# A change to a kernel

A Trainium2 kernel in raw Bass. Each change is traced through the code before it is run; then its result is given, and at the end why.

## The inputs

From the reference program:

~~~python
D_MODEL = 1024
BATCH = 1
SEQ = 256
DEPTH = 2
CHUNK = 64
Q_BLOCK = 128
N_A_LAYERS = (DEPTH + 1) // 2
N_B_LAYERS = DEPTH - N_A_LAYERS
A_HEADS = 16
A_HEAD_DIM = D_MODEL // A_HEADS
B_HEADS = 16
NOPE_DIM = 64
ROPE_DIM = 32
V_DIM = 64
Q_RANK = 768
KV_RANK = 256
ROPE_THETA = 10000.0
N_EXPERTS = 16
N_GROUPS = 4
EXPERTS_PER_GROUP = N_EXPERTS // N_GROUPS
GROUP_SCORE_TOP = 2
TOP_K = 2
D_EXPERT = 512
EPS = 1e-6
DEPTH_2 = 4
N_MIXERS = 3
N_RET = (DEPTH_2 + 2) // 3
N_MOBA = (DEPTH_2 + 1) // 3
N_DIFF = DEPTH_2 // 3
RET_HEADS = 4
RET_DK = D_MODEL // RET_HEADS
RET_DV = 2 * RET_DK
RET_CHUNK = 128
ROPE_BASE = 10000.0
ATTN_HEADS = 16
HEAD_DIM = D_MODEL // ATTN_HEADS
MOBA_BLOCK = 256
MOBA_TOPK = 3
MOBA_Q_CHUNK = 16
DIFF_HEADS = ATTN_HEADS // 2
DIFF_V_DIM = 2 * HEAD_DIM
ATTN_Q_BLOCK = 128
REL_BUCKETS = 32
REL_MAX_EXACT = REL_BUCKETS // 2
REL_MAX_DISTANCE = 1024
D_FF = 4 * D_MODEL
NEG = -1e30
_drawn_inputs = setup_inputs
def setup_inputs(seed=0):
    out = dict(first_inputs(seed))
    for name, value in second_inputs(seed + 1).items():
        if name != "x":
            out[name + "_2"] = value
    return out
def setup_inputs(seed=0):
    import zlib
    import numpy as np
    out = dict(_drawn_inputs(seed))
    spreads = {}
    factors = {'b_norm_g': 8.0,
     'b_q_norm_g': 8.0,
     'moba_q_norm_2': 8.0,
     'moba_k_norm_2': 8.0,
     'diff_q_norm_2': 8.0,
     'diff_k_norm_2': 8.0,
     'diff_subln_2': 22.395}
    for name, (base, spread) in spreads.items():
        noise = np.random.default_rng([zlib.crc32(name.encode()), seed]).standard_normal(out[name].shape)
        drawn = base * np.exp(spread * noise) if base else spread * noise
        out[name] = __import__('jax').numpy.asarray(drawn.astype(out[name].dtype))
    for name, factor in factors.items():
        out[name] = (out[name] * factor).astype(out[name].dtype)
    return out
~~~

## The kernel

This version passes the check below. Parts that the changes do not touch are left out, as marked.

~~~python
from contextlib import ExitStack
import numpy as np
import concourse.bass as bass
from concourse import mybir
F32 = mybir.dt.float32
F32R = mybir.dt.float32r
I32 = mybir.dt.int32
ALU = mybir.AluOpType
ACT = mybir.ActivationFunctionType
X = mybir.AxisListType.X
P = 128
S = 256
TB = S // P
D = 1024
KD = D // P
# ... lines 16 to 35 left out
PIECE = 2048
# ... lines 37 to 50 left out
def shape_constants():
# ... lines 52 to 57 left out
    ident = np.eye(P, dtype=f)
# ... lines 59 to 75 left out
    return {
        "squares": np.concatenate([ident, upto], 1),
# ... lines 78 to 89 left out
class Plan:
# ... lines 91 to 95 left out
    def take(self, what, k=1):
        at = self.n.get(what, 0)
        self.n[what] = at + k
        return at
    def fills(self, k):
        return [Use(self.take("use"), fill=self.take("fill")) for _ in range(k)]
    def chunk(self, *what, size=PIECE):
        self.streamed.append(what)
        self.sizes += [size, size]
        return self.take("chunk")
    def proj(self, *what, size=PIECE):
        return Use(self.take("use"), chunk=self.chunk(*what, size=size))
    def mods(self, k):
        return [(self.take("mod"), use) for use in self.fills(k)]
    def stat(self, cols, length):
        self.stats.append((cols, 1.0 / length))
        return self.take("stat")
class Phase:
    pass
def norm_plan(p, after, late=False, held=False, both=False):
    n = Phase()
    n.after, n.late = after, late
    n.stat = p.stat(TB, D)
    if late and not both:
# ... lines 120 to 127 stand in the diff
    a = Phase()
    a.packed, a.ahead = packed, 2 if held else 4
    a.gate = None
    a.k = list(k)
    a.kq, a.scores = p.fills(2), p.fills(3)
    a.kq, a.scores = a.kq + p.fills(2), a.scores + p.fills(5)
    a.unit = p.take("unit", 2 * HEADS // 4)
    if held:
        a.gate = p.fills(1)[0]
    a.oT = p.fills(2)
    a.high = p.take("high", 2)
    a.wo = [p.chunk("rows", wo, j) for j in range(2)]
    a.update = p.take("update")
    return a
def experts_plan(p, layer, nth, order):
    m = Phase()
    m.nth, m.order = nth, order
    m.norm = norm_plan(p, p.n["update"], late=True, held=True, both=True)
    m.router, m.ranks = p.fills(2)
    m.gather = p.fills(KD // 2)
    m.places = p.fills(1)[0]
    m.unit_use = [Use(p.take("use")) for _ in range(UNITS)]
    m.first = p.take("gated", UNITS)
    m.acts = nth * UNITS
    m.halves, m.evals = {}, {}
    m.gate, m.up, m.down, m.units, m.starts, m.ends, m.needs, m.takes = [], [], [], [], [], [], [], []
    def is_heavy(at):
        return at < EXPERTS and order[at] >= LIGHT * PER_GROUP
    taken = p.n.get("take", 0)
    filled = [0, 0]
    for at, e in enumerate(order):
# ... lines 159 to 162 left out
        if not is_heavy(at):
            m.up.append(p.chunk("expert", "exp_w_up", layer, g, j))
        if at:
            m.down.append(p.chunk("expert", "exp_w_down", layer, order[at - 1] // PER_GROUP, order[at - 1] % PER_GROUP))
        if is_heavy(at):
            m.up.append(p.chunk("expert", "exp_w_up", layer, g, j))
# ... lines 169 to 176 left out
    p.n["take"] = taken
    m.down.append(p.chunk("expert", "exp_w_down", layer, order[-1] // PER_GROUP, order[-1] % PER_GROUP))
    m.runs = [at for at in range(EXPERTS) if is_heavy(at) and m.ends[at]]
    m.added = p.take("added", 2 if len(m.runs) > 1 else 0)
    m.highs = p.take("y_high", LIGHT + 2)
    m.scatter = p.fills(TB)
    m.update = p.take("update")
    return m
def mlp_plan(p, layer):
    m = Phase()
    m.rel = None
    m.norm = norm_plan(p, p.n["update"], late=True)
    m.first, m.ready = p.take("gated", FF_PARTS), p.take("ready", FF_PARTS)
    m.up, m.down = [], []
    for j in range(FF_PARTS):
        if layer == 0 and j == 2:
            m.rel = p.fills(1)[0]
        m.up.append(p.proj("cols", "w_up_2", layer, j))
# ... lines 195 to 197 left out
    m.update = p.take("update")
    return m
def retention_plan(p, j):
    r = Phase()
    r.norm = norm_plan(p, p.n["update"], late=True)
    r.proj = [p.proj("cols" if c < 4 else "tok", "ret_w_in_2", j, c) for c in range(RET_IN // 512)]
    r.scores = p.fills(RH)
    r.head = p.take("head", RH)
    r.stat = [p.stat(TB, RDV) for _ in range(RH)]
    r.oT = p.fills(4)
    r.high = p.take("high", 4)
    r.wo = [p.chunk("rows", ("ret_w_out_2", j), c) for c in range(RH * RDV // 512)]
    r.update = p.take("update")
    return r
def softmax_layer_plan(p, name, diff):
    a = Phase()
    a.norm = norm_plan(p, p.n["update"], late=True)
    a.proj = [p.proj("tok", name + "_w_in_2", 0, c) for c in range(6)]
    a.qk_stat = [p.stat(TB * HEADS, HD) for _ in range(2)]
    a.qk_normed = p.take("qk_normed", 2)
# ... lines 218 to 223 left out
def make_plan():
    p = Plan()
    p.n["update"] = 0
    p.columns = p.fills(1)[0]
    p.take("mod", FIRST_MODS)
    p.a_norm = norm_plan(p, 0)
    p.f_logit = p.fills(1)[0]
# ... lines 231 to 246 left out
    lt.after = p.n["update"]
    lt.stat, lt.scaled, lt.high = p.stat(TB, D), p.take("scaled"), p.take("high", 4)
# ... lines 249 to 284 left out
def build(nc, w, table, out, rel_scratch):
    plan = make_plan()
    ctx = ExitStack()
    with ctx:
        def sb(name, shape, dt=F32):
            return ctx.enter_context(nc.sbuf_tensor(name, shape, dt))
        def sem(name):
            return ctx.enter_context(nc.semaphore(name))
# ... lines 293 to 296 left out
        hT_high = sb("hT_high", [P, KD, S], F32R)
        hT_low = sb("hT_low", [P, KD, S], F32R)
# ... lines 299 to 340 left out
        ident, upto_m = squares[:, 0:P], squares[:, P:2 * P]
# ... lines 342 to 376 left out
        for_kv = hT_high, hT_low
# ... lines 378 to 391 left out
        win_high = rounded[:, 4096:7168].rearrange("p (k t) -> p k t", k=KD)
        win_low = rounded[:, 7168:10240].rearrange("p (k t) -> p k t", k=KD)
# ... lines 394 to 403 left out
        y_heavy = ([hT_high[:, 4 * i:4 * i + 4, :] for i in range(2)], [hT_low[:, 4 * i:4 * i + 4, :] for i in range(2)])
# ... lines 405 to 423 left out
        A_G, KV_G, B_G, FFN_G, N1_G, N2_G, C_IN, BQ_G, LAT_G = 0, 8, 16, 24, 40, 72, 104, 112, 118
        MOD_B = P
        MOD = {0: 0, "kv": 48, 1: 64}
        SH1, SC1, G1, SH2, SC2, G2 = (k * KD for k in range(6))
        pairs = [ctx.enter_context(nc.psum_tensor(f"pair{i}", [P, 1024], F32)) for i in range(2)]
# ... lines 429 to 434 stand in the diff
        c_loaded = sem("c_loaded")
        const_loaded = sem("const_loaded")
        later_loaded = sem("later_loaded")
        x_loaded = sem("x_loaded")
        raw_loaded = [[sem(f"raw_loaded{i}_{q}") for q in range(2)] for i in range(RAW)]
# ... lines 440 to 465 left out
        updated = sem("updated")
# ... lines 467 to 495 left out
        max_ready = sem("max_ready")
        probs_ready = sem("probs_ready")
        pT_done = sem("pT_done")
        pT_ready = sem("pT_ready")
        pv_done = sem("pv_done")
# ... lines 501 to 506 stand in the diff
        b_modulated = sem("b_modulated")
        queries_ready = sem("queries_ready")
        rope_keys_ready = sem("rope_keys_ready")
        r_pv_done = sem("r_pv_done")
        r_taken = sem("r_taken")
# ... lines 512 to 526 left out
        def wait_full(eng, use):
            if use.chunk is not None:
# ... lines 529 to 531 left out
        def wait_emptied(eng, use):
            eng.wait_ge(emptied[use.u % 2], use.u // 2 + 1)
# ... lines 534 to 538 left out
        def r_blocks(j):
            if j < 2:
                return hT_high[:, 4 * j:4 * j + 4, :], hT_low[:, 4 * j:4 * j + 4, :]
# ... lines 542 to 556 left out
        def window(k, w):
# ... lines 558 to 560 left out
            return hT_high[:, k, ws], hT_low[:, k, ws]
        def y_half(w):
            return Y[:, (w % 2) * D:(w % 2 + 1) * D]
# ... lines 564 to 578 left out
        def tokpair(ap):
            return ap.rearrange("p (b n) -> p b n", b=TB)
# ... lines 581 to 618 left out
        block = ctx.enter_context(nc.Block())
        @block.sync
        def _(sp):
# ... lines 622 to 641 left out
            def load(c, src, halves=(0, 1)):
                k = src.shape[1]
                for h in halves:
# ... lines 645 to 648 left out
                    kk, nn = part.shape[1], part.shape[2]
# ... lines 650 to 662 left out
            def load_experts(m):
                sp.wait_ge(updated, TB * m.norm.after)
# ... lines 665 to 684 left out
            for b in range(TB):
                sp.wait_ge(updated, TB * plan.mlp3.update + b + 1)
                sp.dma_start(out[0, b * P:(b + 1) * P, :], x[:, b, :]).then_inc(stored, 16)
            sp.wait_ge(stored, 16 * TB)
        @block.gpsimd
        def _(pool):
# ... lines 691 to 706 left out
            def columns(name, layer=None):
                m = w[name] if layer is None else w[name][layer]
# ... lines 709 to 726 left out
            inverse_rms(plan.moe0.norm.stat)
            wait_piece(pool, 2 * plan.moe0.up[LIGHT * PER_GROUP - 1] + 1)
# ... lines 729 to 731 left out
            pool.wait_ge(updated, TB * plan.latents.after)
# ... lines 733 to 739 left out
            inverse_rms(plan.moe1.norm.stat)
            wait_piece(pool, 2 * plan.moe1.up[13] + 1)
            load_mods(STAGES["moe1"])
            inverse_rms(plan.final_stat)
            pool.wait_ge(updated, TB * (plan.moe1.update + 1))
            pool.dma_start(decay_area, table["decay"]).then_inc(decay_loaded, 16)
            for r in range(plan.final_stat + 1, len(plan.stats)):
                inverse_rms(r)
                if r == plan.mlp2.norm.stat:
                    pool.dma_start(decay_area, table["decay"]).then_inc(decay_loaded, 16)
        @block.tensor
        def _(pe):
            def high_piece(s, k, n):
                return w_high[:, s % HIGH, 0:k * n].rearrange("p (k n) -> p k n", k=k)
            def low_piece(s, k, n):
                return w_low[:, s % HIGH, 0:k * n].rearrange("p (k n) -> p k n", k=k)
            def wait_high(s, q=1):
# ... lines 757 to 775 stand in the diff
                                         start=False, stop=False)
                    wait_low(s)
                    for f in range(4):
                        for k in range(half):
                            kk = j * half + k
# ... lines 781 to 787 stand in the diff
                half = k_blocks // 2
                for j in range(2):
                    if j and other_half is not None:
                        wait_emptied(pe, other_half)
                    if ready is not None:
                        pe.wait_ge(latent_input, ready + j)
                    s = 2 * use.chunk + j
                    high, low = high_piece(s, half, n), low_piece(s, half, n)
                    first = (half + 1) // 2 if half > 1 else half
                    for b, k in [(b, k) for ks in (range(first), range(first, half)) for b in range(TB) for k in ks]:
                        bs = slice(b * P, (b + 1) * P)
                        if b == 0 and k == 0:
                            wait_high(s, 0 if half > 1 else 1)
# ... lines 801 to 806 stand in the diff
                    for b in range(TB):
                        for k in range(half):
                            kk = j * half + k
                            last = nc.tensor.matmul(ps[:, b, 0:n], in_high[:, k0 + kk, b * P:(b + 1) * P], low[:, k, :],
                                                    start=False, stop=(kk == k_blocks - 1))
                    last.then_inc(piece_done, 1)
            def thin_product(use, which, nth, other_half):
                wait_free(pe, use)
                for k in range(KD):
                    if k == KD // 2:
                        wait_emptied(pe, other_half)
                    both = thin_parts[:, which, k].rearrange("p i n -> p (i n)")
                    nc.tensor.matmul(pair(use)[0:32, 0:S], both, hT_high[:, k, :], start=(k == 0), stop=False)
                    last = nc.tensor.matmul(pair(use)[0:16, 0:S], thin_high[:, which, k, :], hT_low[:, k, :],
                                            start=False, stop=(k == KD - 1))
                last.then_inc(thin_summed, 1)
                pe.wait_ge(thin_copied, nth + 1)
                for b in range(TB):
                    ps, tokens = pair(use)[:, 512 + b * 16:512 + (b + 1) * 16], thin_sums[:, b * P:(b + 1) * P]
                    nc.tensor.matmul(ps, tokens, ident[0:32, 0:16], start=True, stop=False)
                    last = nc.tensor.matmul(ps, tokens, ident[0:32, 16:32], start=False, stop=True)
                last.then_inc(fill_done, 1)
            def shift_product(m):
                for k in range(KD):
                    at = MOD[m.nth] + SH2 + k
                    shift = mod[:, at:at + 1].to_broadcast([P, P])
                    nc.tensor.matmul(Y[:, 1536:1536 + EXPERTS], shift, thin_high[:, 1, k, :].bitcast(F32), start=(k == 0), stop=False)
                    last = nc.tensor.matmul(Y[:, 1536:1536 + EXPERTS], shift, thin_low[:, 1, k, :].bitcast(F32),
                                            start=False, stop=(k == KD - 1))
# ... lines 836 to 848 left out
            def down_product(c, high_in, low_in, first, last_one, between=None):
                for j in range(2):
                    if j and between is not None:
                        between()
                    s = 2 * c + j
                    high, low = high_piece(s, 2, D), low_piece(s, 2, D)
                    wait_high(s)
                    if last_one and j == 1:
                        wait_low(s)
                        for b in range(TB):
                            bs = slice(b * P, (b + 1) * P)
                            for n in range(2):
                                y, ns = y_sum[:, b, n * 512:(n + 1) * 512], slice(n * 512, (n + 1) * 512)
                                for k in range(2):
                                    hi_in, lo_in = high_in[:, 2 + k, bs], low_in[:, 2 + k, bs]
                                    nc.tensor.matmul(y, hi_in, high[:, k, ns], start=False, stop=False)
                                    nc.tensor.matmul(y, lo_in, high[:, k, ns], start=False, stop=False)
# ... lines 866 to 868 left out
                    for b in range(TB):
                        for n in range(2):
                            y, ns = y_sum[:, b, n * 512:(n + 1) * 512], slice(n * 512, (n + 1) * 512)
                            for k in range(2):
                                kk = 2 * j + k
                                nc.tensor.matmul(y, high_in[:, kk, b * P:(b + 1) * P], high[:, k, ns],
                                                 start=(first and kk == 0), stop=False)
                                nc.tensor.matmul(y, low_in[:, kk, b * P:(b + 1) * P], high[:, k, ns],
                                                 start=False, stop=False)
                    wait_low(s)
                    for b in range(TB):
                        for n in range(2):
                            y, ns = y_sum[:, b, n * 512:(n + 1) * 512], slice(n * 512, (n + 1) * 512)
                            for k in range(2):
                                kk = 2 * j + k
                                last = nc.tensor.matmul(y, high_in[:, kk, b * P:(b + 1) * P], low[:, k, ns],
                                                        start=False, stop=False)
                    last.then_inc(piece_done, 1)
            def transposes(use, src, k0, n=4, waits=None):
                ps = quads(pair(use)[:, :])
                wait_free(pe, use)
                for b in range(TB):
                    if waits is not None:
                        waits(b)
                    for k in range(n):
                        last = nc.tensor.transpose(ps[:, k, b * P:(b + 1) * P],
                                                   src[:, b, (k0 + k) * P:(k0 + k + 1) * P], ident)
                last.then_inc(fill_done, 1)
            def keep_busy(n):
                for _ in range(n):
                    nc.tensor.matmul(Y[:, 0:P], ident, upto_m, start=True, stop=True)
            def norm(n, between=None):
                def waits(b):
                    if n.late:
                        pe.wait_ge(updated, TB * (n.after - 1) + b + 1)
                    else:
                        pe.wait_ge(scaled, TB * n.scaled + b + 1)
                transposes(n.uses[0], x if n.late else xn, 0, waits=waits)
                transposes(n.uses[1], x if n.late else xn, 4)
                if between is not None:
# ... lines 909 to 914 stand in the diff
                        j = at + i * (out.shape[1] // P) + k
                        last = nc.tensor.matmul(out[:, k * P:(k + 1) * P], mod[:, j:j + 1].to_broadcast([P, P]), ident,
                                                start=True, stop=True)
                return last
            def turn_heads(use, src, g, dh):
                wait_free(pe, use)
                ps = quads(pair(use)[:, :])
                for b in range(TB):
                    for i in range(4):
                        last = nc.tensor.transpose(ps[0:dh, i, b * P:(b + 1) * P],
                                                   heads_of(src, dh)[:, b, 4 * g + i, :], ident)
                last.then_inc(fill_done, 1)
            def attention(a, dh, q, k, v, qT, kT, o, dv, o_wait, v_wait, gate_at=None, q_wait=None):
                def turn_inputs(j):
                    if q_wait is not None:
                        q_wait(j)
                    if a.packed:
                        for use, src in zip(a.kq[2 * j:2 * j + 2], (q, k)):
                            transposes(use, tokpair(src), 4 * j)
# ... lines 934 to 954 left out
                def turn_round(n):
# ... lines 956 to 959 left out
                    for i in range(4):
                        for kb in range(qb + 1):
                            last = nc.tensor.transpose(pT_ps[:, i, kb * P:(kb + 1) * P],
                                                       probs_of(a, n)[:, i, kb * P:(kb + 1) * P], ident)
                    last.then_inc(pT_done, 1)
                def weigh(n):
# ... lines 966 to 969 left out
                    for i in range(4):
                        h, at_o = 4 * g + head_at(i), head_at(i) * dv
                        v0 = (h * HD) if dv == HD else (h // 2) * dv
                        for kb in range(qb + 1):
                            last = nc.tensor.matmul(o_ps[n % 2][:, at_o:at_o + dv],
                                                    pT_of(a, n)[:, i, kb * P:(kb + 1) * P],
                                                    tokpair(v)[:, kb, v0:v0 + dv], start=(kb == 0), stop=(kb == qb))
# ... lines 977 to 984 left out
                for n in range(8):
# ... lines 986 to 993 left out
                    if n == 5 and a.gate is not None:
                        wait_free(pe, a.gate)
                        gate_rows([pair(a.gate)[:, :]], gate_at).then_inc(fill_done, 1)
                    if n == 6:
                        o_wait(0)
                        transposes(a.oT[0], tokpair(o), 0)
                def turn_rest():
                    o_wait(1)
                    transposes(a.oT[1], tokpair(o), 4)
                pe.wait_ge(o_taken, a.unit + 8)
                for j in range(2):
                    wait_emptied(pe, a.oT[j])
                    down_product(a.wo[j], hT_high[:, 4 * j:4 * j + 4, :], hT_low[:, 4 * j:4 * j + 4, :], j == 0, j == 1,
# ... lines 1007 to 1058 left out
            def experts(m):
                other_half = norm(m.norm, lambda: shift_product(m))
# ... lines 1061 to 1065 left out
                def into_hidden(c, out, units, h):
                    s = 2 * c + h
                    high, low = high_piece(s, 4, 512), low_piece(s, 4, 512)
# ... lines 1069 to 1091 left out
                def turn(units):
                    for v, _ in units:
                        pe.wait_ge(product_ready, m.first + v + 1)
                        for f in range(4):
                            last = nc.tensor.transpose(unit_up(m, v)[:, f * P:(f + 1) * P],
                                                       unit_prod[:, v % 2, f * P:(f + 1) * P], ident)
                        last.then_inc(turned, 1)
                def down(at):
# ... lines 1100 to 1104 left out
                    for h in range(2):
                        s = 2 * m.down[at] + h
                        high, low = high_piece(s, 2, D), low_piece(s, 2, D)
                        first, end = m.starts[at] and h == 0, m.ends[at] and h == 1
                        wait_high(s)
                        for v, w in units:
                            for n in range(2):
                                y, ns = y_half(w)[:, n * 512:(n + 1) * 512], slice(n * 512, (n + 1) * 512)
                                for k in range(2):
                                    nc.tensor.matmul(y, gated_high[:, v % 2, 2 * h + k, 0:WIN], high[:, k, ns],
                                                     start=(first and k == 0), stop=False)
                                    nc.tensor.matmul(y, gated_low[:, v % 2, 2 * h + k, 0:WIN], high[:, k, ns],
# ... lines 1117 to 1133 left out
                def return_tokens(b, n, windows):
                    out, ns = pair(m.scatter[b])[:, n * 512:(n + 1) * 512], slice(n * 512, (n + 1) * 512)
                    for w in windows:
                        high, low = y_parts(w)
                        lhs = sel_T[:, w, b * P:(b + 1) * P]
                        nc.tensor.matmul(out, lhs, high[:, ns], start=(w == 0), stop=False)
# ... lines 1140 to 1142 left out
                for at in range(EXPERTS):
# ... lines 1144 to 1151 left out
                    if heavy or follows_heavy:
                        turn(earlier)
# ... lines 1154 to 1161 left out
                    elif at and not follows_heavy:
                        turn(earlier)
                    up_free(units)
                    into_hidden(m.up[at], unit_up, units, 0)
                    into_hidden(m.up[at], unit_up, units, 1)
# ... lines 1167 to 1174 left out
                turn(last_units)
# ... lines 1176 to 1178 left out
                for b in range(TB):
                    for n in range(2):
                        return_tokens(b, n, range(LIGHT))
                wait_taken(pe, m, LIGHT + 1)
                for b in range(TB):
# ... lines 1184 to 1206 stand in the diff
                wait_emptied(pe, r.proj[7])
                def scores(h):
                    use = r.scores[h]
                    ps = pair(use)
                    wait_free(pe, use)
# ... lines 1212 to 1218 left out
                def weigh(h):
# ... lines 1220 to 1222 left out
                    o = tokpair(Y[:, (h % 2) * 1024:(h % 2 + 1) * 1024])
# ... lines 1224 to 1245 left out
            nc.tensor.transpose(pair(use)[:, 0:P], rows[:, 0:P], ident)
            nc.tensor.transpose(pair(use)[:, P:2 * P], rows[:, P:2 * P], ident).then_inc(fill_done, 1)
# ... lines 1248 to 1252 left out
            other_half = norm(plan.a_norm, the_other_two)
            pe.wait_ge(thin_ready, 1)
            thin_product(plan.f_logit, 0, 0, other_half)
            for j in range(6):
                token_product(plan.a_proj[j])
# ... lines 1258 to 1286 left out
            for j in range(2):
                for b in range(TB):
                    pe.wait_ge(scaled, TB * lt.scaled + b + 1)
                    for k in range(4 * j, 4 * j + 4):
                        last = nc.tensor.transpose(Y[:, k * S + b * P:k * S + (b + 1) * P], xn[:, b, k * P:(k + 1) * P], ident)
                last.then_inc(latent_turned, 1)
            token_product(plan.kv_down, KD, KV_RANK + ROPE, inputs=for_kv, ready=1)
            token_product(plan.dq[0], inputs=for_b, ready=3)
# ... lines 1295 to 1297 left out
            for b in range(TB):
                for k in range(2):
                    last = nc.tensor.transpose(quads(pair(use)[:, :])[:, k, b * P:(b + 1) * P],
                                               ckv[:, b, k * P:(k + 1) * P], ident)
            last.then_inc(fill_done, 1)
            token_product(plan.dq[1], KD, 256, inputs=for_b, ready=3)
            wait_emptied(pe, plan.ckvT)
            token_product(plan.kv_up[0], 2)
            token_product(plan.kv_up[1], 2)
# ... lines 1307 to 1309 left out
            token_product(plan.kv_up[2], 2)
            token_product(plan.kv_up[3], 2)
# ... lines 1312 to 1320 left out
            token_product(plan.uq[0], 6, k0=2)
            turn_keys(0)
            token_product(plan.uq[1], 6, k0=2)
            pe.wait_ge(hT_high_made, lt.high + 4)
# ... lines 1325 to 1327 left out
            token_product(plan.uq[2], 6, k0=2)
# ... lines 1329 to 1333 left out
                pe.wait_ge(queries_ready, j + 1)
            attention(plan.att_b, QK_B, b_q, b_k, b_v, b_qT, b_kT, b_o, HD,
                      attention_done(plan.att_b), values_kept(plan.kv_up[-1]), MOD[1] + G1, queries_turned)
            for mod_use in plan.out_b_mods:
                modulation(mod_use)
            experts(plan.moe1)
# ... lines 1340 to 1348 stand in the diff
                        pe.wait_ge(o_ready, j + 1)
                    dv = 2 * HD
                else:
                    o_wait, dv = attention_done(a.att), HD
                attention(a.att, HD, q_area, k_area, v_area, qT_area, kT_area, o_area, dv, o_wait,
                          values_kept(a.proj[5]))
# ... lines 1355 to 1359 left out
        @block.scalar
        def _(se):
# ... lines 1362 to 1366 left out
            def high(s):
# ... lines 1368 to 1374 left out
            def feed(n):
                while fed[0] < min(n, len(plan.sizes)):
                    high(fed[0])
                    fed[0] += 1
            def squares_of(src, dst, stat, waits=None, scales=None):
                for b in range(TB):
                    if waits is not None:
                        waits(b)
                    scale = {} if scales is None else {"scale": scales[:, b:b + 1]}
                    last = nc.scalar.activation(dst[b], src[b], ACT.Square, accum_out=ss[:, stat % 2, b:b + 1], **scale)
                last.then_inc(squared, 1)
            def norm_squares(n, scratch):
                def waits(b):
                    if n.after:
                        se.wait_ge(updated, TB * (n.after - 1) + b + 1)
# ... lines 1390 to 1392 left out
            def norm_high(n, g, shift=None, tmp=None):
                for j, use in enumerate(n.uses):
                    wait_full(se, use)
                    ps = quads(pair(use)[:, :])
                    for i in range(4):
                        k = 4 * j + i
                        if shift is None:
                            last = nc.scalar.activation(hT_high[:, k, :], ps[:, i, :], ACT.Identity, scale=g[:, k:k + 1])
                        else:
# ... lines 1402 to 1409 stand in the diff
                wait_full(se, use)
                nc.scalar.activation(dst, src, ACT.Copy).then_inc(emptied[use.u % 2], 1)
            def copy_chunk(dst, use, src):
                feed(2 * use.chunk + 4)
                copy_out(dst, use, src)
                feed(2 * use.chunk + 5)
            def high_of(dst, use, n, g=None):
                wait_full(se, use)
                ps = quads(pair(use)[:, :])
                if g is None:
                    last = nc.scalar.activation(dst, ps, ACT.Copy)
                else:
                    for k in range(n):
                        last = nc.scalar.activation(dst[:, k, :], ps[:, k, :], ACT.Identity, scale=g[:, k:k + 1])
                last.then_inc(hT_high_made, 1)
            def attention(a, dh, qT, q_scale=None, o_scale=None, o=None, o_stat=None):
                copy = ACT.Copy if q_scale is None else ACT.Identity
                more = {} if q_scale is None else {"scale": q_scale}
# ... lines 1428 to 1432 left out
                def o_high(j):
                    use, dst = a.oT[j], hT_high[:, 4 * j:4 * j + 4, :]
                    wait_full(se, use)
                    src = quads(pair(use)[:, :])
                    if o_scale is None:
                        nc.scalar.activation(dst, src, ACT.Copy).then_inc(hT_high_made, 1)
                    else:
                        nc.scalar.activation(dst, src, ACT.Identity, scale=o_scale).then_inc(hT_high_made, 1)
                def o_squares(n):
                    g, qb = n // 2, n % 2
                    se.wait_ge(o_made, n + 1)
                    for i in range(2):
                        at = qb * 4 + (2 * g + i) % 4
                        last = nc.scalar.activation(diff_squares[:, (2 * n + i) % 12], tokpair(o)[:, qb, (2 * g + i) * P:(2 * g + i + 1) * P],
# ... lines 1447 to 1461 left out
                for n in range(8):
# ... lines 1463 to 1465 left out
                    if n == 6 and a.gate is not None:
# ... lines 1467 to 1469 left out
                    if o_stat is not None and n:
                        o_squares(n - 1)
                o_high(0)
                if o_stat is not None:
# ... lines 1474 to 1480 left out
            def experts(m, layer):
                se.wait_ge(ffn_gain, m.nth + 1)
                norm(m.norm, gain)
# ... lines 1484 to 1486 left out
                se.wait_ge(scaled, TB * (m.norm.scaled + 1))
                nc.scalar.activation(xn_high, xn, ACT.Copy).then_inc(xn_high_made, 1)
                def modulated_copy(dst, src, k):
                    at = MOD[layer] + SH2 + k
                    return nc.scalar.activation(dst, src, ACT.Identity, bias=mod[:, at:at + 1], scale=gain[:, k:k + 1])
# ... lines 1492 to 1500 left out
                for j in range(2):
                    for i in range(4):
                        k = 4 * j + i
                        last = modulated_copy(heavy_tmp[:, j, i, :], Y[:, k * S:(k + 1) * S], k)
# ... lines 1505 to 1580 left out
            def retention(r, layer):
# ... lines 1582 to 1586 left out
                for c in range(4):
# ... lines 1588 to 1590 left out
                    se.wait_ge(kept_ready, r.norm.kept + 1)
# ... lines 1592 to 1623 left out
            def by_token(proj, between=None, kept=None):
                for j, use in enumerate(proj):
# ... lines 1626 to 1630 left out
                    else:
                        se.wait_ge(kept_ready, kept + 1)
                        wait_full(se, use)
                        for b in range(TB):
                            last = nc.scalar.activation(dst[:, b, :], src[:, b, :], ACT.Identity,
                                                        scale=rs_kept[:, b:b + 1])
# ... lines 1637 to 1665 left out
            squares_of([x[:, b, :] for b in range(TB)], [xn[:, b, :] for b in range(TB)], lt.stat,
                       lambda b: se.wait_ge(updated, TB * (lt.after - 1) + b + 1))
# ... lines 1668 to 1686 left out
            squares_of([cq[:, b, :] for b in range(TB)],
                       [tokpair(b_tmp)[:, b, 0:Q_RANK] for b in range(TB)], plan.cq_stat)
            feed(2 * plan.dq[1].chunk + 5)
            for j, use in enumerate(plan.kv_up):
# ... lines 1691 to 1700 left out
                if j == 1:
                    high_of(hT_high[:, 2:6, :], plan.cqT[0], 4, cols[:, BQ_G:BQ_G + 4])
                    high_of(hT_high[:, 6:8, :], plan.cqT[1], 2, cols[:, BQ_G + 4:BQ_G + 6])
            for j, use in enumerate(plan.uq):
                copy_chunk(tokpair(b_q)[:, :, j * 512:(j + 1) * 512], use, tokpair(pair(use)[:, :]))
# ... lines 1706 to 1710 left out
            squares_of([x[:, b, :] for b in range(TB)], [xn[:, b, :] for b in range(TB)], plan.final_stat,
                       lambda b: se.wait_ge(updated, TB * plan.moe1.update + b + 1))
# ... lines 1713 to 1717 left out
            def softmax_layer(a, nth, layer):
                norm(a.norm, cols[:, N1_G + layer * KD:N1_G + (layer + 1) * KD])
                by_token(a.proj, kept=a.norm.kept)
# ... lines 1721 to 1728 left out
        @block.vector
        def _(ve):
# ... lines 1731 to 1738 left out
            def low(s):
                n, part = plan.sizes[s], raw[:, s % RAW, 0:plan.sizes[s]]
                ve.wait_ge(high_ready, 2 * s + 2)
                V.tensor_tensor(w_low[:, s % HIGH, 0:n], part, w_high[:, s % HIGH, 0:n].bitcast(F32),
                                ALU.subtract).then_inc(low_ready, 1)
            def feed(n):
                while fed[0] < min(n, len(plan.sizes)):
                    low(fed[0])
                    fed[0] += 1
# ... lines 1748 to 1773 left out
            def gain_of(g, scale, out=gain):
                link(V.scalar_tensor_tensor(out[:], mod[:, scale:scale + KD], 1.0, cols[:, g:g + KD],
                                            ALU.add, ALU.mult))
            def low_of(dst_low, dst_high, use, index, n, g=None):
                ve.wait_ge(hT_high_made, index + 1)
                ps = quads(pair(use)[:, :])
                if g is None:
                    last = V.tensor_tensor(dst_low, ps, dst_high.bitcast(F32), ALU.subtract)
                else:
                    for k in range(n):
                        gk = g if g.shape[1] == 1 else g[:, k:k + 1]
                        last = V.scalar_tensor_tensor(dst_low[:, k, :], ps[:, k, :], gk,
                                                      dst_high[:, k, :].bitcast(F32), ALU.mult, ALU.subtract)
                empties(use, last)
            def scale_rows(n):
                ve.wait_ge(rs_ready, n.stat + 1)
                for b in range(TB):
# ... lines 1791 to 1796 stand in the diff
                    if shift is None:
                        low_of(hT_low[:, ks, :], hT_high[:, ks, :], use, n.high + j, 4, g[:, ks])
                        continue
                    ve.wait_ge(hT_high_made, n.high + j + 1)
                    t = quads_of(tmp, j)
                    link(V.tensor_copy(hT_high[:, ks, :], t))
                    empties(use, V.tensor_tensor(hT_low[:, ks, :], t, hT_high[:, ks, :].bitcast(F32), ALU.subtract))
                feed(n.feed)
# ... lines 1805 to 1811 left out
            def update(last_chunk, gate=None, kept=None, ahead=4):
# ... lines 1813 to 1815 left out
                if kept is not None:
                    ve.wait_ge(kept_ready, kept + 1)
                for b in range(TB):
                    if b:
                        wait_piece(ve, 2 * last_chunk + 1)
                    if kept is not None:
                        V.scalar_tensor_tensor(x[:, b, :], y_sum[:, b, :], rs_kept[:, b:b + 1], x[:, b, :],
                                               ALU.mult, ALU.add).then_inc(updated, 1)
                    elif gate is None:
                        V.tensor_tensor(x[:, b, :], x[:, b, :], y_sum[:, b, :], ALU.add).then_inc(updated, 1)
                    else:
                        link(V.tensor_tensor(xn[:, b, :], gates[:, gate, :], y_sum[:, b, :], ALU.mult))
                        V.tensor_tensor(x[:, b, :], x[:, b, :], xn[:, b, :], ALU.add).then_inc(updated, 1)
            def attention(a, dh, kT, o, scale, bias, k_scale=None, diff=False, o_stat=None):
                def keys(use, j):
                    wait_full(ve, use)
                    src, dst = quads(pair(use)[:, :])[0:dh], quads_of(kT, j)[0:dh]
                    if k_scale is None:
# ... lines 1834 to 1836 left out
                def o_low(j):
                    ks = slice(4 * j, 4 * j + 4)
                    low_of(hT_low[:, ks, :], hT_high[:, ks, :], a.oT[j], a.high + j, 4, subln[:, 0:1] if diff else None)
                def o_scaled(j):
                    ve.wait_ge(rs_ready, o_stat[j] + 1)
                    heads = tokpair(o)[:, :, 512 * j:512 * (j + 1)].rearrange("p b (h d) -> p b h d", d=2 * HD)
                    r = rs[:, o_stat[j] % 2, 0:8].rearrange("p (b h) -> p b h", b=TB)
                    V.tensor_tensor(heads, heads, spread(r, 3, 2 * HD), ALU.mult).then_inc(o_ready, 1)
                def start(n):
# ... lines 1846 to 1848 left out
                    empties(use, V.scalar_tensor_tensor(s, quads(pair(use)[:, :])[:, :, 0:nk], scale,
# ... lines 1850 to 1852 left out
                def finish(n):
# ... lines 1854 to 1860 left out
                    o_g = tokpair(o)[:, qb, g * 256:(g + 1) * 256]
# ... lines 1862 to 1888 left out
            def routing(m):
# ... lines 1890 to 1908 left out
                def by_block(ap):
# ... lines 1910 to 1915 left out
                V.tensor_tensor(by_block(here), by_block(mark), spread(first, 2, GROUPS), ALU.is_equal).then_inc(here_ready, 1)
# ... lines 1917 to 1964 left out
            def gated_low_of(at):
                ve.wait_ge(gated_high_made, at + 1)
                V.tensor_tensor(gated_low[:, at % 2], prod[:], gated_high[:, at % 2].bitcast(F32),
                                ALU.subtract).then_inc(gated_ready, 1)
            def experts(m, layer):
# ... lines 1970 to 1986 left out
                for j, use in enumerate(m.gather):
# ... lines 1988 to 1991 left out
                    V.tensor_tensor(win_low[:, ks, :], win_tmp[:, j % 2], win_high[:, ks, :].bitcast(F32),
                                    ALU.subtract).then_inc(win_ready, 1)
# ... lines 1994 to 2001 left out
                for j in range(2):
# ... lines 2003 to 2005 left out
                    V.tensor_tensor(hT_low[:, ks, :], heavy_tmp[:, j], hT_high[:, ks, :].bitcast(F32),
                                    ALU.subtract).then_inc(win_ready, 1)
# ... lines 2008 to 2014 left out
                def products(at):
                    wait_piece(ve, 2 * m.up[at] + 1)
# ... lines 2017 to 2021 left out
                def y_lows(at):
# ... lines 2023 to 2025 left out
                    for i, (_, wn) in enumerate(m.units[at]):
# ... lines 2027 to 2046 left out
                        V.tensor_tensor(y_parts(wn)[1], src, y_parts(wn)[0].bitcast(F32),
                                        ALU.subtract).then_inc(y_taken, 1)
# ... lines 2049 to 2088 left out
                for b, use in enumerate(m.scatter):
# ... lines 2090 to 2092 left out
                    V.tensor_tensor(x[:, b, :], x[:, b, :], xn[:, b, :], ALU.add).then_inc(updated, 1)
# ... lines 2094 to 2108 left out
            def mlp(m, layer):
                norm(m.norm, cols[:, N2_G + layer * KD:N2_G + (layer + 1) * KD])
                keep(m.norm, squared_too=True)
                for j in range(FF_PARTS):
# ... lines 2113 to 2117 left out
                    ve.wait_ge(gated_ready, m.ready + j)
# ... lines 2119 to 2137 left out
            def retention(r, layer):
                norm(r.norm, cols[:, N1_G + layer * KD:N1_G + (layer + 1) * KD])
                ve.wait_ge(rs_ready, r.norm.stat + 1)
# ... lines 2141 to 2156 left out
                def finish(h):
                    ve.wait_ge(rs_ready, r.stat[h] + 1)
                    link(V.tensor_tensor(head_rs[:, h % 2, :], rs[:, r.stat[h] % 2, 0:TB], rs_kept[:], ALU.mult))
                    if h == 0:
                        wait_emptied(ve, r.proj[11])
# ... lines 2162 to 2170 left out
                ve.wait_ge(decay_loaded, 16 if r is plan.ret0 else 32)
# ... lines 2172 to 2199 left out
            V.tensor_tensor(thin_low[:, 0], thin[:, 0], thin_high[:, 0].bitcast(F32), ALU.subtract).then_inc(thin_ready, 1)
# ... lines 2201 to 2211 left out
            V.scalar_tensor_tensor(logf[:], cumq[:], 0.0, logw[:], ALU.min, ALU.subtract).then_inc(logf_ready, 1)
# ... lines 2213 to 2239 left out
            for j in range(6):
# ... lines 2241 to 2246 left out
                if j == 2:
                    ve.wait_ge(thin_high_made, 2)
                    V.tensor_tensor(thin_low[:, 1], thin[:, 1], thin_high[:, 1].bitcast(F32), ALU.subtract).then_inc(thin_ready, 1)
# ... lines 2250 to 2273 left out
            def latent_inputs(i):
                parts, tmp = ((for_kv, xn_tmp), (for_b, b_tmp))[i // 2]
                t, ks = quads_of(tmp, i % 2), slice(4 * (i % 2), 4 * (i % 2) + 4)
                ve.wait_ge(hT_high_made, lt.high + i + 1)
                link(V.tensor_copy(parts[0][:, ks, :], t))
                V.tensor_tensor(parts[1][:, ks, :], t, parts[0][:, ks, :].bitcast(F32),
                                ALU.subtract).then_inc(latent_input, 1)
# ... lines 2281 to 2361 left out
            for b in range(TB):
                V.scalar_tensor_tensor(x[:, b, :], x[:, b, :], rs[:, plan.final_stat % 2, b:b + 1], final_gain,
                                       ALU.mult, ALU.mult).then_inc(updated, 1)
# ... lines 2365 to 2415 left out
~~~

## The check

Each version is built for the chip and then run in the instruction-level simulator with its race detector on. The run must end, and the outputs must be finite and agree with the reference within bounds. A version can fail by a data race, a semaphore race, a deadlock, NaN or inf, wrong values, a read of memory that it has not written, or a refusal by the build. The simulator fills memory that was never written with NaN and refuses most reads of bytes that still belong to an earlier tile.

## Change 1, to the kernel above

~~~diff
--- before.py
+++ after.py
@@ -120,8 +120,12 @@
         n.kept = p.take("kept")
     else:
         n.scaled = p.take("scaled")
-    n.uses = p.fills(2)
-    n.high = p.take("high", 2)
+    n.by_block = late and not both
+    if n.by_block:
+        n.turn, n.block = p.take("turn", 2), p.take("block", KD)
+    else:
+        n.uses = p.fills(2)
+        n.high = p.take("high", 2)
     n.feed = 2 * p.n.get("chunk", 0) + (0 if held else HIGH)
     return n
 def attention_plan(p, wo, packed=True, held=False, k=()):
@@ -429,6 +433,7 @@
         Y = ctx.enter_context(nc.psum_tensor("Y", [P, 2048], F32))
         first_mods = [Y[:, 512 * i:512 * i + 4] for i in range(FIRST_MODS)]
         y_sum = Y[:, :].rearrange("p (b n) -> p b n", b=TB)
+        norm_ps = Y[:, :].rearrange("p (b k t) -> p k b t", b=TB, k=KD)
         pT_ps = Y[:, 0:1024].rearrange("p (h t) -> p h t", h=4)
         o_ps = [Y[:, 1024:1536], Y[:, 1536:2048]]
         rows_loaded = sem("rows_loaded")
@@ -501,6 +506,9 @@
         o_taken = sem("o_taken")
         o_ready = sem("o_ready")
         o_made = sem("o_made")
+        norm_turned = sem("norm_turned")
+        norm_high_made = sem("norm_high_made")
+        norm_block_made = sem("norm_block_made")
         latent_turned = sem("latent_turned")
         latent_input = sem("latent_input")
         latent_ready = sem("latent_ready")
@@ -757,19 +765,19 @@
                 pe.wait_ge(high_ready, 2 * s + q + 1)
             def wait_low(s):
                 pe.wait_ge(low_ready, s + 1)
-            def transposed_product(use, other_half=None):
+            def transposed_product(use, ready=None):
                 ps = quads(pair(use)[:, :])
                 wait_free(pe, use)
                 half = KD // 2
                 for j in range(2):
-                    if j and other_half is not None:
-                        wait_emptied(pe, other_half)
                     s = 2 * use.chunk + j
                     high, low = high_piece(s, half, 512), low_piece(s, half, 512)
                     for f, k in [(f, k) for q in range(2) for f in range(4) for k in range(2 * q, 2 * q + 2)]:
                         if f == 0 and k % 2 == 0:
                             wait_high(s, k // 2)
                         kk = j * half + k
+                        if f == 0 and ready is not None:
+                            ready(kk)
                         nc.tensor.matmul(ps[:, f, :], high[:, k, f * P:(f + 1) * P], hT_high[:, kk, :],
                                          start=(kk == 0 and f % 2 == 0), stop=False)
                         nc.tensor.matmul(ps[:, f, :], high[:, k, f * P:(f + 1) * P], hT_low[:, kk, :],
@@ -781,7 +789,7 @@
                             last = nc.tensor.matmul(ps[:, f, :], low[:, k, f * P:(f + 1) * P], hT_high[:, kk, :],
                                                     start=False, stop=(kk == KD - 1 and f % 2 == 1))
                     last.then_inc(piece_done, 1)
-            def token_product(use, k_blocks=KD, n=512, other_half=None, inputs=(hT_high, hT_low), k0=0, ready=None):
+            def token_product(use, k_blocks=KD, n=512, other_half=None, inputs=(hT_high, hT_low), k0=0, ready=None, block_ready=None):
                 ps = tokpair(pair(use)[:, :])
                 in_high, in_low = inputs
                 wait_free(pe, use)
@@ -801,6 +809,8 @@
                         elif b == 0 and k == first:
                             wait_high(s)
                         kk = j * half + k
+                        if b == 0 and block_ready is not None:
+                            block_ready(kk)
                         nc.tensor.matmul(ps[:, b, 0:n], in_high[:, k0 + kk, bs], high[:, k, :], start=(kk == 0), stop=False)
                         nc.tensor.matmul(ps[:, b, 0:n], in_low[:, k0 + kk, bs], high[:, k, :], start=False, stop=False)
                     wait_low(s)
@@ -909,6 +919,16 @@
                     between()
                 wait_emptied(pe, n.uses[0])
                 return n.uses[1]
+            def norm_by_block(n):
+                for b in range(TB):
+                    pe.wait_ge(updated, TB * (n.after - 1) + b + 1)
+                    for k in range(KD):
+                        last = nc.tensor.transpose(norm_ps[:, k, b, :], x[:, b, k * P:(k + 1) * P], ident)
+                        if b == TB - 1 and k % 4 == 3:
+                            last.then_inc(norm_turned, 1)
+                def ready(k):
+                    pe.wait_ge(norm_block_made, n.block + k + 1)
+                return ready
             def gate_rows(outs, at):
                 for i, out in enumerate(outs):
                     for k in range(out.shape[1] // P):
@@ -1184,23 +1204,23 @@
                     return_tokens(b, 0, range(LIGHT, LIGHT + 2))
                     return_tokens(b, 1, range(LIGHT, LIGHT + 2)).then_inc(fill_done, 1)
             def mlp(m):
-                other_half = norm(m.norm)
+                ready = norm_by_block(m.norm)
                 for j in range(FF_PARTS + 1):
                     if j == 2 and m.rel is not None:
                         pe.wait_ge(rel_in_loaded, 16 * N_REL)
                         wait_free(pe, m.rel)
                         nc.tensor.matmul(pair(m.rel)[0:16, 0:S], rel_in, onehot, start=True, stop=True).then_inc(fill_done, 1)
                     if j < FF_PARTS:
-                        transposed_product(m.up[j], other_half=None if j else other_half)
+                        transposed_product(m.up[j], None if j else ready)
                     if j:
                         pe.wait_ge(gated_ready, m.ready + j)
                         at = (m.first + j - 1) % 2
                         down_product(m.down[j - 1], gated_high[:, at], gated_low[:, at], j == 1, j == FF_PARTS)
             def retention(r):
-                other_half = norm(r.norm)
+                ready = norm_by_block(r.norm)
                 for c, use in enumerate(r.proj):
                     if c < 4:
-                        transposed_product(use, other_half=None if c else other_half)
+                        transposed_product(use, None if c else ready)
                     else:
                         token_product(use)
                 wait_emptied(pe, r.proj[3])
@@ -1340,9 +1360,9 @@
             retention(plan.ret0)
             mlp(plan.mlp0)
             def softmax_layer(a, nth, mlp_plan_):
-                other_half = norm(a.norm)
+                ready = norm_by_block(a.norm)
                 for use in a.proj:
-                    token_product(use, other_half=other_half if use is a.proj[0] else None)
+                    token_product(use, block_ready=ready if use is a.proj[0] else None)
                 pe.wait_ge(qk_ready, nth)
                 if a.diff:
                     def o_wait(j):
@@ -1402,8 +1422,14 @@
                             last = nc.scalar.activation(quads_of(tmp, j)[:, i, :], ps[:, i, :], ACT.Identity,
                                                         bias=mod[:, shift + k:shift + k + 1], scale=g[:, k:k + 1])
                     last.then_inc(hT_high_made, 1)
+            def norm_highs(n, g):
+                for k in range(KD):
+                    if k % 4 == 0:
+                        se.wait_ge(norm_turned, n.turn + k // 4 + 1)
+                    nc.scalar.activation(tokpair(hT_high[:, k, :]), norm_ps[:, k], ACT.Identity,
+                                         scale=g[:, k:k + 1]).then_inc(norm_high_made, 1)
             def norm(n, g):
-                norm_high(n, g)
+                (norm_highs if n.by_block else norm_high)(n, g)
                 norm_squares(n, tokpair(qT_area))
                 feed(n.feed)
             def copy_out(dst, use, src):
@@ -1791,6 +1817,13 @@
                     V.tensor_scalar(xn[:, b, :], x[:, b, :], rs[:, n.stat % 2, b:b + 1], None,
                                     ALU.mult).then_inc(scaled, 1)
             def norm(n, g, shift=None, tmp=None):
+                if n.by_block:
+                    for k in range(KD):
+                        ve.wait_ge(norm_high_made, n.block + k + 1)
+                        V.scalar_tensor_tensor(tokpair(hT_low[:, k, :]), norm_ps[:, k], g[:, k:k + 1],
+                                               tokpair(hT_high[:, k, :].bitcast(F32)), ALU.mult, ALU.subtract).then_inc(norm_block_made, 1)
+                    feed(n.feed)
+                    return
                 tmp = xn_tmp if tmp is None else tmp
                 for j, use in enumerate(n.uses):
                     ks = slice(4 * j, 4 * j + 4)
~~~

### Trace

1. Hunks in order.
- `norm_plan`: late norms other than the experts' take 2 `turn` and 8 `block` counts, instead of two fills and two `high`.
- `build`: a view `norm_ps` of `Y` (2048 fp32 columns, four banks), and three semaphores.
- `transposed_product`: `other_half` becomes `ready`, called per block.
- `token_product`: `block_ready` is added.
- PE: `norm_by_block` is added. `mlp`, `retention` and `softmax_layer` use it.
- ScalarE: `norm_highs` writes `hT_high` by block from `norm_ps`.
- VectorE: a branch of `norm` writes `hT_low` by block and returns after `feed`.

2. Plan counts. `p.n["high"]` no longer advances for these norms, and `norm_highs` does not increment `hT_high_made`, so later `x.high` indices still match. Two fills and two uses vanish together, which keeps the parity of `use.u % 2` and the counts `use.u // 2 + 1`. In the printed code, `empties` and `wait_full` for those uses go with the old branch. Counting balances per norm: `norm_turned` gets 2, at (b=1,k=3) and (b=1,k=7); `norm_high_made` gets 8 and `norm_block_made` gets 8.

3. Addresses. `"p (b k t) -> p k b t"` with b=2, k=8, t=128 puts (k,b) at column b·1024 + k·128. For b=0, k 0–3 lie in bank 0 and k 4–7 in bank 1; for b=1 they lie in banks 2 and 3. Each transpose output is 128 columns inside one bank. `norm_ps[:, k]` is [128, 2, 128], the shape of `tokpair(hT_high[:, k, :])`. It reads two banks from PSUM, which ScalarE and VectorE may do. The VectorE instruction has a single PSUM tensor input; `g` and `hT_high` are in SBUF.

4. Can PE overwrite `Y` while the preceding update reads it? `update` reads `y_sum[:, b]`, columns b·1024 to b·1024+1023, and increments `updated` at the write of `x[:, b]`. PE waits `TB * (n.after - 1) + b + 1` before writing precisely that half. With b=0 done, PE writes banks 0–1 while VectorE may read banks 2–3. In the gated form, the `y_sum` read comes before the `x` write and `link` stands between them. The same wait orders the read of `x[:, b]`. For `ret0` the preceding update is the final gain in `x`; it depends on the scatter, itself fed by the `Y` windows already copied out. That order holds.

5. PE against ScalarE in banks. After (1,3), `norm_turned` rises once. ScalarE may then read blocks 0–3, banks 0 and 2. PE at that moment writes (1,4) to (1,7), bank 3. (0,0)–(0,7) came earlier, and the Trainium skill's PSUM page says matmuls start and complete in program order, so one increment covers every earlier transpose. For k=4 ScalarE waits for the second increment, after which PE writes nothing to `Y` in this norm. No PE write meets a read in one bank.

6. ScalarE against VectorE. Trip k=0: ScalarE reads banks 0 and 2 and increments. VectorE then reads block 0 of banks 0 and 2 while ScalarE may read block 1 of the same banks. The columns differ and both only read. Is that a fault? The PSUM page says that two reading engines in one bank and quadrant raise `PSUM_COLLISION` on the device. The old path had one increment after four blocks, so its VectorE read waited for the ScalarE reads of that pair. This is a real new overlap at k 0–2 and 4–6. At k=3 to 4, ScalarE moves to banks 1 and 3 while VectorE is in 0 and 2. Nothing printed orders the reads. Whether the simulator's detector treats read with read as a conflict is not shown; bytes are not modified by either party, so values are unaffected in an ordinary race model. It stays open as the main risk.

7. `hT_high` and `hT_low` overwritten too early? ScalarE waits for `norm_turned`, which PE raises after all its earlier matmuls, including those that read the old `hT` blocks. VectorE's wait on `norm_high_made` inherits that order. Old VectorE reads of `hT_high` for lows precede the PE products that used those lows. Closed by `se.wait_ge(norm_turned, n.turn + k // 4 + 1)`.

8. Reads by the product. `transposed_product`, j=0: order is q=0, f=0, k=0,1, so `ready(0)` and `ready(1)` come before the first matmul of each block; f=1..3 reuse them. q=1 gives `ready(2)`, `ready(3)`; j=1 gives 4–7. The low-weight pass follows within the same half. `token_product`: half=4, first=2, order b=0 k=0,1, then b=1, then b=0 k=2,3. `ready(kk)` at b=0 again precedes b=1. `norm_block_made` from VectorE also implies the ScalarE high of that block. Later products of the phase follow on PE.

9. Reuse of `Y` after the norm. In `mlp`, `down_product` at j=1 writes `Y` after product 0 waited for block 7, hence after both engines' last reads of `norm_ps`. In `retention` and `softmax_layer`, the writes to `Y` follow the projections in the printed PE order. `ready` and `block_ready` take the place of `wait_emptied(pe, n.uses[0])` and `other_half`; `wait_free(pe, use)` still guards the product's own pair.

10. Deadlock? PE transposes need only `updated`. ScalarE's `norm_highs` needs only those, and VectorE only ScalarE. PE's `wait_high` on the first piece can hold PE, but only after both `norm_turned` increments, so ScalarE and VectorE reach `feed(n.feed)` as before. No cycle appears.

11. Names. `norm_ps` is defined in `build` before the blocks. `n.by_block` is set for every `norm_plan`. The experts' norm keeps `uses` and `high`, because `both=True`; the early norm has `late=False`. Callers of `transposed_product` in omitted lines cannot be checked; those printed pass the new argument by position.

12. Weighing. Sums, gains and block layout are unchanged, so wrong values and NaN have no source. The riskiest new access is the VectorE read of `norm_ps[:, k]` beside ScalarE's read of block k+1 in the same bank; its data dependence is closed by `ve.wait_ge(norm_high_made, n.block + k + 1)`, and only a detector that counts two reads would object. PE-to-reader bank separation is closed by the `k % 4 == 3` increment. The forecast is a pass, with a bank-conflict report as the chief alternative.

Verdict before the run: it passes the check (chance of passing: 72 in 100).

### Result

The version failed with a data race.

~~~text
PsumBankConflict: PSUM bank conflict (core 0): DVE READ(Y) and the earlier Activation READ(Y) both use PSUM bank 4, partitions 0-31, and nothing orders them: the earlier instruction is Activation instruction #848 and engine DVE is only synchronized with Activation instructions through #845.
Prior Instruction I-18832 : ACT Activation out=[dt.float32r@hT_high_set+768:[[2048, 128], [1, 256]]] in=[dt.float32@Y_set+384:[[2048, 128], [1024, 2], [1, 128]], 0, dt.float32@cols_set+43:[[256, 128], [1, 1]], 0] func=ActivationFunctionType.Identity  update:S[norm_high_made]++1
Current Instruction I-22348 : DVE TensorScalarPtr wait:S[norm_high_made]>=1 out=[dt.float32r@hT_low_set:[[2048, 128], [1, 256]]] in=[dt.float32@Y_set:[[2048, 128], [1024, 2], [1, 128]], dt.float32@cols_set+40:[[256, 128], [1, 1]], dt.float32@hT_high_set:[[2048, 128], [1, 256]]] op0=AluOpType.mult reverse0=False op1=AluOpType.subtract reverse1=False apply_transpose=False is_tensor_scalar_addr=False is_scalar_tensor_tensor=True is_tensor_tensor_scan=False negate_second_output=False  update:S[norm_block_made]++1
~~~

## Trying a fix

Step 6 found it. In `PsumBankConflict`, the DVE read waits for `norm_high_made` at 1, covering block 0; Activation #848 reads `Y_set+384`, block 3, likewise in bank 4. VectorE must wait for all four ScalarE reads of a bank pair; per-block increments can stay.

~~~diff
--- before.py
+++ after.py
@@ -1820,5 +1820,5 @@
                 if n.by_block:
                     for k in range(KD):
-                        ve.wait_ge(norm_high_made, n.block + k + 1)
+                        ve.wait_ge(norm_high_made, n.block + k // 4 * 4 + 4)
                         V.scalar_tensor_tensor(tokpair(hT_low[:, k, :]), norm_ps[:, k], g[:, k:k + 1],
                                                tokpair(hT_high[:, k, :].bitcast(F32)), ALU.mult, ALU.subtract).then_inc(norm_block_made, 1)
~~~

VectorE reads blocks 0 to 3 only after ScalarE has finished them; ScalarE can then be only in the other two banks. Blocks 4 to 7 wait for all eight highs. ScalarE never waits for VectorE inside this loop, so the longer wait adds no cycle, and the counts remain eight per norm. PE still receives each block separately. The remaining risk is a use of `Y` or of the pairs in omitted lines that the first message hid; a pass is likelier. Chance of passing: 85 in 100.

The patched version passed the check.

The run confirms that waiting for the group's last high clears the bank conflict and exposes no other fault; the patched version was not run on a chip. The patch cures the fault. It gives up the overlap of VectorE's lows with ScalarE's highs inside each group of four blocks, while groups may still overlap and PE still receives each block by its own `norm_block_made` increment. The printed code shows no second place to mend.

## Why change 1 failed

The Trainium skill's PSUM page gives the deciding rule: two engines on one bank × quadrant collide, reads against reads included. Before the change, the single `hT_high_made` increment after four blocks kept VectorE out until ScalarE had read them all. A chip would be harmed when the reads overlap: `PSUM_COLLISION` came on 20/20 measured executes, and colliding readers mostly get wrong data. This kernel itself was not run there.

The trace in hindsight. Step 6 found the very overlap and then left it open: "Whether the simulator's detector treats read with read as a conflict is not shown; bytes are not modified by either party, so values are unaffected in an ordinary race model." That put an ordinary race model in place of the PSUM rule the step had just cited. The check's list of failures names a data race but not a PSUM bank conflict, so the text of the check did not settle the question; the PSUM page's rule did.

Step 6 names block k+1 beside block k, but ScalarE may be reading any of blocks 1 to 3, all in the same banks, while VectorE is at block 0. Step 12 rightly says that `norm_high_made` closes the data dependence, but that wait orders only the highs up to and including the same block's before its low. Its claims that wrong values "have no source" and that "only a detector that counts two reads would object" are false by the PSUM page, since unmodified bytes do not protect colliding readers. The patched version restores the protection that step 6 noted in the old path, one wait for four highs, and keeps the increments by block.

To carry over. When a change splits one semaphore increment over several PSUM blocks into one per block, list the bank of each block: accesses by two different engines to one bank and quadrant need an order, even when they touch different columns and even when both are reads, as here between ScalarE and VectorE.
